# A change to a kernel

A Trainium2 kernel in raw Bass. Each change is traced through the code before it is run; then its result is given, and at the end why.

## The inputs

From the reference program:

~~~python
D_MODEL = 1024
BATCH = 1
SEQ = 1024
DEPTH = 2
POOL_WINDOWS = (2, 4, 8, 16)
N_POOL_GROUPS = 4
POOL_GROUP = D_MODEL // N_POOL_GROUPS
HEAD_DIM = 64
N_HEADS = D_MODEL // HEAD_DIM
N_KV_HEADS = 4
GROUP_SIZE = N_HEADS // N_KV_HEADS
N_BRANCH = 3
CMP_LEN = 32
CMP_STRIDE = 16
CMP_HIDDEN = 4 * HEAD_DIM
SLC_LEN = 64
N_SEL = 4
WINDOW = 256
Q_BLOCK = 128
FORCED_SCORE = 1.0e4
N_BUCKETS = 32
MAX_DISTANCE = 128
D_FF = (7 * D_MODEL) // 2
N_EXPERTS = 8
TOP_K = 2
EPS = 1e-6
NEG = -1e30
TINY = 1e-30
kernel_name = "yoco_pool_nsa_moe_hybrid"
_drawn_inputs = setup_inputs
def setup_inputs(seed: int = 0) -> dict:
    key = jax.random.key(seed)
    ks = iter(jax.random.split(key, 32))
    f32 = jnp.float32
    def nrm(shape, fan_in):
        return jax.random.normal(next(ks), shape, f32) * (fan_in ** -0.5)
    def gain(shape):
        return 1.0 + 0.05 * jax.random.normal(next(ks), shape, f32)
    n_a = DEPTH // 2
    n_b = DEPTH - n_a
    n_dense = (DEPTH + 1) // 2
    n_moe = DEPTH // 2
    HD = N_HEADS * HEAD_DIM
    return {
        "x": jax.random.normal(next(ks), (BATCH, SEQ, D_MODEL), f32),
        "rel_bias": 0.5 * jax.random.normal(next(ks), (N_BUCKETS, N_HEADS), f32),
        "norm_mix": gain((DEPTH, D_MODEL)),
        "norm_ffn": gain((DEPTH, D_MODEL)),
        "pool_w": nrm((n_a, N_POOL_GROUPS, POOL_GROUP, POOL_GROUP), POOL_GROUP),
        "pool_scale": gain((n_a, D_MODEL)),
        "norm_kv": gain((D_MODEL,)),
        "w_kv": nrm((D_MODEL, 2 * N_BRANCH * N_KV_HEADS * HEAD_DIM), D_MODEL),
        "g_k": gain((N_BRANCH, HEAD_DIM)),
        "cmp_pos": 0.1 * jax.random.normal(next(ks), (2, CMP_LEN, HEAD_DIM), f32),
        "cmp_w1": nrm((2, CMP_LEN * HEAD_DIM, CMP_HIDDEN), CMP_LEN * HEAD_DIM),
        "cmp_w2": nrm((2, CMP_HIDDEN, HEAD_DIM), CMP_HIDDEN),
        "w_qg": nrm((n_b, D_MODEL, HD + N_BRANCH * N_HEADS), D_MODEL),
        "g_q": gain((n_b, HEAD_DIM)),
        "w_o": nrm((n_b, HD, D_MODEL), HD),
        "ffn_wg": nrm((n_dense, D_MODEL, D_FF), D_MODEL),
        "ffn_wu": nrm((n_dense, D_MODEL, D_FF), D_MODEL),
        "ffn_wd": nrm((n_dense, D_FF, D_MODEL), D_FF),
        "router": nrm((n_moe, D_MODEL, N_EXPERTS), D_MODEL),
        "moe_wg": nrm((n_moe, N_EXPERTS, D_MODEL, D_FF), D_MODEL),
        "moe_wu": nrm((n_moe, N_EXPERTS, D_MODEL, D_FF), D_MODEL),
        "moe_wd": nrm((n_moe, N_EXPERTS, D_FF, D_MODEL), D_FF),
    }
def setup_inputs(seed=0):
    import zlib
    import numpy as np
    out = dict(_drawn_inputs(seed))
    spreads = {}
    factors = {'norm_kv': 2.702, 'g_k': 4.384, 'g_q': 4.023}
    for name, (base, spread) in spreads.items():
        noise = np.random.default_rng([zlib.crc32(name.encode()), seed]).standard_normal(out[name].shape)
        drawn = base * np.exp(spread * noise) if base else spread * noise
        out[name] = __import__('jax').numpy.asarray(drawn.astype(out[name].dtype))
    for name, factor in factors.items():
        out[name] = (out[name] * factor).astype(out[name].dtype)
    return out
~~~

## The kernel

This version passes the check below. Parts that the changes do not touch are left out, as marked.

~~~python
import concourse.bass as bass
from concourse import mybir
from contextlib import ExitStack, contextmanager
F32, F32R, I32, U32 = mybir.dt.float32, mybir.dt.float32r, mybir.dt.int32, mybir.dt.uint32
ALU, ACT, AX = mybir.AluOpType, mybir.ActivationFunctionType, mybir.AxisListType
SEQ, TILES, EPS = 1024, 8, 1e-6
N_GRP, GRP = 4, 256
N_EXP = 8
N_HEADS, N_KV, DH = 16, 4, 64
N_BUCKETS = 32
NEG, LOWEST = -1e30, -3.0e38
NEAR, CB = 384, 120
VEC = NEAR + 16 * 128
MAX_JOBS, JOB_COUNT_AT, WIDTH_ENDS_AT, WIDTH_COUNTS_AT = 13, 56, 56, 62
JOB_WIDTHS, LONGEST, RECORD_WORDS = (128, 224, 256, 320, 352, 384), 3, 68
# ... lines 16 to 29 left out
P = 128
D = 1024
KT = D // P
# ... lines 33 to 38 left out
DENSE_W = 512
def swiglu_jobs(nc, name, wgu, wd, jobs, n_jobs, gather, put, stores, last_base, ident, widths, ready=None, after=None, row_weights=None):
    CAP = -(-max(widths) // P)
    with ExitStack() as ctx:
        new_semaphore = ctx.enter_context(phase_semaphores(nc))
        def sb(n, shape, dt=F32):
            return ctx.enter_context(nc.sbuf_tensor(f"{name}_{n}", shape, dt))
        def sem(n):
            return new_semaphore(f"{name}_{n}")
        if ready:
            stage, gu_raw, s_gu_loaded = ready
        else:
            stage, gu_raw = sb("stage", [P, CAP, D]), [sb(f"gu_raw{r}", [P, 2 * D]) for r in range(4)]
# ... lines 52 to 55 left out
        ids = sb("ids", [P, CAP], mybir.dt.uint32)
# ... lines 57 to 61 left out
        act_gate = [sb(f"act_gate{s}", [P, CAP * P]) for s in range(2)]
        hid = [sb(f"hid{s}", [P, CAP * P]) for s in range(2)]
        hid_hi = [sb(f"hid_hi{s}", [P, GROUP, CAP * P], F32R) for s in range(2)]
        hid_lo = [sb(f"hid_lo{s}", [P, GROUP, CAP * P], F32R) for s in range(2)]
        ht_hi = sb("ht_hi", [P, KT, CAP * P], F32R)
        ht_lo = sb("ht_lo", [P, KT, CAP * P], F32R)
        yacc = sb("yacc", [P, CAP, D])
        ps = [ctx.enter_context(nc.psum_tensor(f"{name}_ps{b}", [P, 512], F32)) for b in range(8)]
        gate_ps, up_ps, y_ps = ps[0:4:2], ps[1:4:2], ps[4:8]
        s_wd_loaded = [sem(f"wd_loaded{s}") for s in range(2)]
        s_gu_hi, s_gu_lo = sem("gu_hi_done"), sem("gu_lo_done")
        s_wd_hi, s_wd_lo = sem("wd_hi_done"), sem("wd_lo_done")
        s_gate, s_gu = sem("gate_done"), sem("gu_done")
        s_silu, s_hid, s_hhi, s_hlo = sem("silu_done"), sem("hid_done"), sem("hid_hi_done"), sem("hid_lo_done")
        s_yready, s_yadded = sem("y_ready"), sem("y_added")
        s_ring_done = sem("ring_done")
        s_zeroed, s_stored, s_store_seen = sem("yacc_zeroed"), sem("y_stored"), sem("store_seen")
# ... lines 79 to 84 stand in the diff
        def field(eng, j, f, lo, hi):
            return eng.value_load(jobs[0:1, bass.ds(j * E_REC + f, 1)], min_val=lo, max_val=hi)
        def per_height(eng, j, body):
            if len(widths) == 1:
                body(-(-widths[0] // P))
                return
            height = field(eng, j, 2, 1, CAP)
# ... lines 92 to 118 left out
        def _(sp):
            def source(j):
                return field(sp, j, 0, 0, wd.shape[0] // FF - 1)
            def load_gate_up(ws, j, n, r, first=False):
                if not first:
                    sp.wait_ge(s_gu_lo, j * MT + n + (3 - RING))
                tile = n if not isinstance(n, int) or n < MT else n - MT
                sp.dma_start(gu_raw[r][:, :], wgu[bass.ds((ws * MT + tile) * P, P), :]).then_inc(s_gu_loaded[r], 16)
            def load_down(ws, j, q, b):
                sp.wait_ge(s_wd_lo, j * NG + q + 1)
                src = wd[bass.ds((ws * NG + q) * GROUP * P, GROUP * P), :]
                sp.dma_start(wd_raw[b][:, :, :], src.rearrange("(a p) d -> p a d", p=P)).then_inc(s_wd_loaded[b], 16)
# ... lines 131 to 137 stand in the diff
            with sp.Fori(0, job_count(sp)) as j:
                ws = source(j)
                with sp.Fori(0, IN_JOB // 2) as it:
                    for b in range(2):
                        load_down(ws, j, it * 2 + b, b)
                        for s in range(2):
# ... lines 144 to 151 left out
            if RING > 2:
                ended = job_count(sp)
                for r in range(2, RING):
                    sp.wait_ge(s_gu_loaded[r], gu_load_count(ended, r, r))
                    sp.sem_inc(s_ring_done, 1)
            if after:
                sp.wait_ge(s_stored, 16 * stores)
                after(sp)
        @block.gpsimd
        def _(pool):
            def clear():
                for b in range(2):
                    pool.memset(hid_hi[b][:, :, :].bitcast(F32), 0.0).then_inc(s_hid_zeroed, 1)
# ... lines 165 to 177 stand in the diff
                    unit = 12 // tiles
                    pool.wait_ge(s_yadded, j * 24 * NG + (24 * NG + unit * (2 * t + 2)))
                    pool.sem_inc(s_store_seen, 1)
                put(pool, j, base, yacc, s_stored, per_height, tile_done)
                pool.wait_ge(s_stored, j * (16 * stores) + 16 * stores)
# ... lines 183 to 189 stand in the diff
            def split(j, n, s, r):
                act.wait_ge(s_gu_loaded[r], gu_load_count(j, n, r))
                act.wait_ge(s_gu, j * MT + n + 1)
                act.copy(gu_hi[s][:, :, :, :].rearrange("p a k c -> p (a k c)"), gu_raw[r][:, :]).then_inc(s_gu_hi, 1)
            split(0, 0, 0, 0)
            tr_hi(0)
            split(0, 1, 1, 1)
            act.wait_ge(s_hid_zeroed, 4)
            def one_job(j, W):
                def job(W):
# ... lines 200 to 206 left out
                    def hidhi(N, Q, s, b):
                        act.wait_ge(s_yready, Q * 24 + 24)
                        if W == P:
                            act.wait_ge(s_hid_tr, N + 1)
                            act.copy(hid_hi[b][:, s, 0:W], up_ps[s][:, 0:W]).then_inc(s_hhi, 1)
                        else:
                            act.wait_ge(s_hid, N + 3)
                            act.copy(hid_hi[b][:, s, 0:W], hid[s][:, 0:W]).then_inc(s_hhi, 1)
                    def wdhi(q, b):
# ... lines 216 to 218 left out
                        act.copy(wd_hi[b][:, :, :], wd_raw[b][:, :, :]).then_inc(s_wd_hi, 1)
# ... lines 220 to 245 left out
                tr_hi(j + 1)
            each_width(act, one_job)
        @block.vector
        def _(dve):
            dve.sem_inc(s_hid, 2)
            dve.sem_inc(s_yadded, 24)
# ... lines 252 to 258 stand in the diff
            def split(j, n, s, r):
                dve.wait_ge(s_gu_hi, j * MT + n + 1)
                dve.tensor_tensor(gu_lo[s][:, :, :, :].rearrange("p a k c -> p (a k c)"), gu_raw[r][:, :],
                                  gu_hi[s][:, :, :, :].rearrange("p a k c -> p (a k c)"), ALU.subtract).then_inc(s_gu_lo, 1)
            split(0, 0, 0, 0)
            tr_lo(0)
            split(0, 1, 1, 1)
            dve.wait_ge(s_hid_zeroed, 4)
            def one_job(j, W):
                def job(W):
# ... lines 269 to 275 left out
                    def hidlo(N, s, b):
                        dve.wait_ge(s_hhi, N + 1)
                        dve.tensor_tensor(hid_lo[b][:, s, 0:W], up_ps[s][:, 0:W] if W == P else hid[s][:, 0:W],
                                          hid_hi[b][:, s, 0:W], ALU.subtract).then_inc(s_hlo, 1)
                    def wdlo(q, b):
                        dve.wait_ge(s_wd_hi, j * NG + q + 1)
                        dve.tensor_tensor(wd_lo[b][:, :, :], wd_raw[b][:, :, :], wd_hi[b][:, :, :], ALU.subtract).then_inc(s_wd_lo, 1)
# ... lines 283 to 301 left out
                    if row_weights:
                        base = field(dve, j, 1, 0, last_base)
                        dve.wait_ge(s_yadded, j * 24 * NG + 24)
                        dve.sem_inc(s_last_seen, 1)
                        dve.tensor_copy(row_weights[1][:, :], row_weights[0][:, bass.ds(base, LONGEST)]).then_inc(s_row_weights, 1)
# ... lines 307 to 325 left out
                        hidlo(j * MT + (MT - 1), 1, 1)
                    add_y(NG - 2)
                    tr_lo(j + 1)
                    add_y(NG - 1)
                job(W)
            each_width(dve, one_job)
        @block.tensor
# ... lines 333 to 341 stand in the diff
                    if k >= 4:
                        pe.wait_ge(s_tr_lo, j1 * KT + (k - 3))
                    for t in range(CAP):
                        last = pe.transpose(ps[k % 4][:, t * P:(t + 1) * P], stage[:, t, k * P:(k + 1) * P], ident)
                    last.then_inc(s_tr, 1)
            transpose_rows(0)
            def one_job(j, W):
                def job(W):
                    tiles = -(-W // P)
                    unit = 12 // tiles
                    def gate_up(n, s):
# ... lines 353 to 359 left out
                        for half, (out, done) in enumerate(((gate_ps[s], s_gate), (up_ps[s], s_gu))):
                            for k in range(KT):
                                pe.matmul(out[:, 0:W], gu_hi[s][:, half, k, :], ht_hi[:, k, 0:W], start=(k == 0), stop=False)
                                pe.matmul(out[:, 0:W], gu_hi[s][:, half, k, :], ht_lo[:, k, 0:W], start=False, stop=False)
                                last = pe.matmul(out[:, 0:W], gu_lo[s][:, half, k, :], ht_hi[:, k, 0:W],
                                                 start=False, stop=(k == KT - 1))
                            last.then_inc(done, 1)
                    def rows_by_weights(n, s):
                        both = gate_ps[s][:, 0:2 * P].rearrange("p (a c) -> p a c", a=2)
                        for k in range(KT):
                            pe.matmul(both, ht_hi[:, k, 0:P], gu_hi[s][:, :, k, :], start=(k == 0), stop=False)
                            pe.matmul(both, ht_lo[:, k, 0:P], gu_hi[s][:, :, k, :], start=False, stop=False)
                        pe.wait_ge(s_gu_lo, j * MT + n + 3)
                        for k in range(KT - 1):
                            pe.matmul(both, ht_hi[:, k, 0:P], gu_lo[s][:, :, k, :], start=False, stop=False)
                        for half, done in enumerate((s_gate, s_gu)):
                            pe.matmul(both[:, half, :], ht_hi[:, KT - 1, 0:P], gu_lo[s][:, half, KT - 1, :],
                                      start=False, stop=(half == 1)).then_inc(done, 1)
                    def turn_hidden(n, s):
# ... lines 379 to 381 left out
                        pe.transpose(up_ps[s][:, 0:P], hid[s][:, 0:P], ident).then_inc(s_hid_tr, 1)
# ... lines 383 to 386 left out
                    def down(q, b):
# ... lines 388 to 390 left out
                        for u in range(2 * tiles):
# ... lines 392 to 394 left out
                            for a in range(GROUP):
                                rows = slice(t * P, (t + 1) * P)
                                cols = slice(h * 512, (h + 1) * 512)
                                pe.matmul(out, hid_hi[b][:, a, rows], wd_hi[b][:, a, cols], start=(a == 0), stop=False)
                                pe.matmul(out, hid_hi[b][:, a, rows], wd_lo[b][:, a, cols], start=False, stop=False)
# ... lines 400 to 402 left out
                    pe.wait_ge(s_tr_lo, j * KT + KT)
# ... lines 404 to 417 left out
                    else:
                        pe.sem_inc(s_hid_tr, MT)
# ... lines 420 to 424 left out
class Chain:
    def __init__(self, eng, sem, base):
        self.eng, self.sem, self.base, self.n = eng, sem, base, 0
    def step(self, instruction):
        self.n += 1
        instruction.then_inc(self.sem, 1)
        self.eng.wait_ge(self.sem, self.base + self.n)
# ... lines 432 to 446 left out
def pool_mixer(nc, x, gain_mix, gain_ffn, pool_scale, pool_w, bands, x_mid, h_ffn, identity, ident, ffn_jobs, dense_jobs,
               k_gains, k_gain_dram, rel_bias, onehot, vec_dram, ffn_wgu, ready):
    NB1, NK = N_BUCKETS + 1, (2 * N_KV + 1) * DH
    stage, gu_raw, s_gu_loaded = ready
    STAGED = DENSE_W // P
    with ExitStack() as ctx:
        new_semaphore = ctx.enter_context(phase_semaphores(nc))
        def sb(n, shape, dt=F32):
            return ctx.enter_context(nc.sbuf_tensor(f"pool_{n}", shape, dt))
        def sem(n):
            return new_semaphore(f"pool_{n}")
# ... lines 458 to 474 left out
        s_small, s_gains, s_table, s_neg, s_product, s_vec_mm, s_vec_made, s_stored = (
# ... lines 476 to 483 left out
        def rows(dram, i):
            return dram[i * P:(i + 1) * P, :]
        @block.sync
        def _(sp):
            sp.dma_start(xt[0][:, :], rows(x, 0)).then_inc(s_x[0], 16)
            sp.dma_start(g_mix[:, :], broadcast_rows(gain_mix, D)).then_inc(s_g_mix, 16)
            sp.dma_start(band[:, :, :, :], bands).then_inc(s_band, 16)
            sp.dma_start(xt[1][:, :], rows(x, 1)).then_inc(s_x[1], 16)
            sp.dma_start(w[:, :, :, :], pool_w.rearrange("g (k p) d -> p g k d", p=P)).then_inc(s_w, 16)
            sp.dma_start(xt[2][:, :], rows(x, 2)).then_inc(s_x[2], 16)
            sp.dma_start(g_scale[:, :], broadcast_rows(pool_scale, D)).then_inc(s_g_scale, 16)
            sp.dma_start(g_ffn[:, :], broadcast_rows(gain_ffn, D)).then_inc(s_g_ffn, 16)
            for i in range(3, TILES):
                sp.dma_start(xt[i][:, :], rows(x, i)).then_inc(s_x[i], 16)
# ... lines 498 to 501 left out
            sp.dma_start(ident, identity).then_inc(s_small, 16)
            sp.dma_start(dense_jobs[:, :], ffn_jobs).then_inc(s_small, 16)
            def store_h(i):
                sp.wait_ge(s_hf, i + 1)
                if i >= STAGED:
                    sp.dma_start(rows(h_ffn, i), hf[(i - STAGED) % 3][:, :]).then_inc(s_hf_out[(i - STAGED) % 3], 16)
            for i in range(TILES):
                sp.wait_ge(s_mid, i + 1)
                sp.dma_start(rows(x_mid, i), mid[i % 3][:, :]).then_inc(s_mid_out[i % 3], 16)
# ... lines 511 to 515 left out
            sp.dma_start(k_gain_dram, gk[:, :]).then_inc(s_stored, 16)
            store_h(TILES - 1)
            sp.wait_ge(s_vec_made, len(spans))
            sp.dma_start(vec_dram, vec[:, :]).then_inc(s_stored, 16)
            sp.wait_ge(s_small, 32)
            sp.wait_ge(s_stored, 32)
# ... lines 522 to 525 left out
        def _(pool):
            pool.memset(minus_half[:, :], -0.5).then_inc(s_half, 1)
            pool.wait_ge(s_half, 1)
            def rstd(n, rs, ss, i, sums_made, done):
                pool.wait_ge(sums_made, i + 1)
                pool.sem_inc(s_seen, 1)
# ... lines 532 to 542 left out
        def _(act):
# ... lines 544 to 557 left out
            for i in range(TILES):
# ... lines 559 to 561 left out
                act.copy(diff[i % 2][:, :, :], d_ps[i % 2][:, :, :]).then_inc(s_diff, 1)
# ... lines 563 to 567 left out
            for n, (a, b) in enumerate(spans):
                act.wait_ge(s_vec_mm, n + 1)
                act.copy(vec[:, a:b], vec_ps[n][0:N_HEADS, 0:b - a]).then_inc(s_vec_made, 1)
# ... lines 571 to 642 left out
def project_heads(nc, x_mid, y_ffn, w_kvq, w_gate, chunk_gains, k_gain, ident, x1, qkv, kt_dram, qt_dram, gates, raw, w_lo1,
# ... lines 644 to 648 left out
    with ExitStack() as ctx:
        new_semaphore = ctx.enter_context(phase_semaphores(nc))
        def sb(n, shape, dt=F32):
            return ctx.enter_context(nc.sbuf_tensor(f"kvq_{n}", shape, dt))
        def sem(n):
            return new_semaphore(f"kvq_{n}")
# ... lines 655 to 685 left out
        def rows(dram, i):
# ... lines 687 to 698 left out
        def _(sp):
# ... lines 700 to 708 left out
            for i in range(TILES):
                sp.wait_ge(s_sum, i + 1)
                sp.dma_start(rows(x1, i), at[i % 2][:, :]).then_inc(s_x1_out[i % 2], 16)
# ... lines 712 to 741 left out
        def _(pool):
            pool.memset(minus_half[:, :], -0.5).then_inc(s_half, 1)
            pool.wait_ge(s_half, 1)
            def row_scale(i):
                pool.wait_ge(s_sq, i + 1)
                pool.sem_inc(s_seen, 1)
                row_rstd(pool, Chain(pool, s_pool, i), rs[:, i % 2:i % 2 + 1], ss[:, i % 2:i % 2 + 1], D,
                         minus_half[:, 0:1]).then_inc(s_rs, 1)
            def store(n):
                c, i = divmod(n, TILES)
                pool.wait_ge(s_out_made, n + 1)
                if c == 0:
                    pool.dma_start(rows(qkv, i)[:, 0:C], ot[n % 2]).then_inc(s_ot[n % 2], 16)
                else:
                    pool.dma_start(rows(qkv, i)[:, c * C + C // 2:(c + 1) * C], ot[n % 2][:, 0:C // 2]).then_inc(s_ot[n % 2], 16)
            def head_scale(n):
                m, k = n - TILES, head_count(n)
                pool.wait_ge(s_hsum, m + 1)
                pool.sem_inc(s_seen, 1)
# ... lines 761 to 775 left out
        def _(act):
            def load_x(i):
# ... lines 778 to 781 left out
                act.dma_start(at[i % 2][:, :], rows(x_mid, i)).then_inc(s_in[i % 2], 16)
                act.dma_start(bt[i % 2][:, :], rows(y_ffn, i)).then_inc(s_in[i % 2], 16)
# ... lines 784 to 802 left out
            def transposed_x(i):
                act.wait_ge(s_t, i + 1)
                act.copy(xt_hi[:, :, i * P:(i + 1) * P], t_ps[i % 2][:, :, :]).then_inc(s_hi, 1)
# ... lines 806 to 812 left out
            def head_hi(n):
# ... lines 814 to 820 left out
                if n < 3 * TILES:
                    act.copy(k_view(m % 2)[:, :, 0, :].bitcast(F32R), nrm_heads(m % 2, heads))
                    act.copy(k_view(m % 2)[:, :, 1, :].bitcast(F32R), nrm_heads(m % 2, heads)).then_inc(s_hhi, 1)
                else:
                    act.copy(q_view(m % 2)[:, :, 0, :].bitcast(F32R), nrm_heads(m % 2, heads)).then_inc(s_hhi, 1)
            def transposed_heads(n):
# ... lines 827 to 830 left out
                act.copy(tout[m % 2][:, :], t_ps[m % 2][:, :, :].rearrange("p k t -> p (k t)")).then_inc(s_tout_made, 1)
# ... lines 832 to 871 left out
        def _(dve):
# ... lines 873 to 881 left out
            def low_x(i):
                dve.wait_ge(s_hi, i + 1)
                dve.tensor_tensor(xt_lo[:, :, i * P:(i + 1) * P], t_ps[i % 2][:, :, :], xt_hi[:, :, i * P:(i + 1) * P],
                                  ALU.subtract).then_inc(s_lo, 1)
            def weight_lo(c, k):
                dve.wait_ge(s_whi, c * KT + k + 1)
                dve.scalar_tensor_tensor(out=w_lo[c % 2][:, k, :], in0=raw[k // HK][:, k % HK, :], scalar=gains[:, c, k:k + 1],
                                         in1=w_hi[c % 2][:, k, :], op0=ALU.mult, op1=ALU.subtract).then_inc(s_wlo, 1)
            def gate_weight_lo(k):
                dve.wait_ge(s_gate_hi, k + 1)
                dve.scalar_tensor_tensor(out=gate_lo[:, k, :], in0=gate_w[:, k, :], scalar=gains[:, NC, k:k + 1],
                                         in1=gate_hi[:, k, :], op0=ALU.mult, op1=ALU.subtract).then_inc(s_gate_lo, 1)
            def copy_raw(n):
# ... lines 895 to 899 left out
                dve.sem_inc(s_free, 1)
# ... lines 901 to 904 left out
            def scale_heads(n):
# ... lines 906 to 912 left out
                dve.sem_inc(s_free, 1)
                if n < 3 * TILES:
                    dve.tensor_tensor(nrm_heads(s, heads), nrm_heads(s, heads), kg[:, n // TILES - 1:n // TILES, :].to_broadcast([P, heads, DH]), ALU.mult).then_inc(s_norm, 1)
                else:
                    dve.sem_inc(s_norm, 1)
# ... lines 918 to 922 left out
            def head_lo(n):
# ... lines 924 to 926 left out
                if n < 3 * TILES:
                    dve.tensor_tensor(k_view(s)[:, :, 2, :].bitcast(F32R), nrm_heads(s, heads), k_view(s)[:, :, 0, :], ALU.subtract)
                    dve.tensor_tensor(k_view(s)[:, :, 3, :].bitcast(F32R), nrm_heads(s, heads), k_view(s)[:, :, 0, :],
                                      ALU.subtract).then_inc(s_hlo, 1)
                else:
                    dve.tensor_tensor(q_view(s)[:, :, 1, :].bitcast(F32R), nrm_heads(s, heads), q_view(s)[:, :, 0, :],
                                      ALU.subtract).then_inc(s_hlo, 1)
# ... lines 934 to 1049 left out
def compress_keys(nc, zrow, first_w1, pos, w1, w2, kc_gain, ident, kct, vc, load_q):
    NBL = 64
    with ExitStack() as ctx:
        new_semaphore = ctx.enter_context(phase_semaphores(nc))
        def sb(n, shape, dt=F32):
            return ctx.enter_context(nc.sbuf_tensor(f"cmp_{n}", shape, dt))
        def sem(n):
            return new_semaphore(f"cmp_{n}")
# ... lines 1058 to 1075 left out
        s_tr, s_zt, s_blk, s_h, s_hid, s_o, s_fin = (sem(n) for n in ("tr", "zt", "blk", "h", "hid", "o", "fin"))
# ... lines 1077 to 1081 left out
        def _(sp):
# ... lines 1083 to 1086 left out
            for z in range(2):
                sp.wait_ge(s_tr, (z + 1) * N_KV)
# ... lines 1089 to 1098 left out
        def _(act):
            act.dma_start(w1_one[:, :, :], w1[1].rearrange("(l p) n -> p l n", p=P)).then_inc(s_w1, 16)
            for z in range(2):
                for g in range(N_KV):
                    act.wait_ge(s_tr, z * N_KV + g + 1)
                    act.copy(zt[z][:, g, 0:MP], t_ps[g][:, :]).then_inc(s_zt, 1)
# ... lines 1105 to 1109 left out
            for a in range(2):
                act.copy(kst[:, :, a, :], kc[:, :, :]).then_inc(s_st, 1)
            act.wait_ge(s_ktr, 1)
            for g in range(N_KV):
                for copy in range(2):
                    act.copy(kct[:, g, copy * NBL:(copy + 1) * NBL], t_ps[g][:, 0:NBL]).then_inc(s_fin, 1)
# ... lines 1116 to 1141 left out
        def _(pe):
            for z in range(2):
                for g in range(N_KV):
# ... lines 1145 to 1148 left out
                    last.then_inc(s_tr, 1)
            for z in range(2):
                for l in range(16):
# ... lines 1152 to 1162 left out
                    else:
                        pe.wait_ge(s_h, z * 2 + 2)
                        pe.sem_inc(s_h_step, 1)
# ... lines 1166 to 1187 left out
def attend(nc, qkv, kt_dram, qt, load_q, s_q, ot, s_ot_out, kt, kct, vc, gates, win, cmpb, sel_const, row_valid, ident, ot_dram, first_sum, shared,
           first_out_weights):
    with ExitStack() as ctx:
        new_semaphore = ctx.enter_context(phase_semaphores(nc))
        def sb(n, shape, dt=F32):
            return ctx.enter_context(nc.sbuf_tensor(f"att_{n}", shape, dt))
        def sem(n):
            return new_semaphore(f"att_{n}")
        R = N_HEADS // N_KV
        NBL, NSB = 64, 16
# ... lines 1198 to 1212 left out
        s_ps = [ctx.enter_context(nc.psum_tensor(f"att_s{s}", [P, SEQ], F32)) for s in range(2)]
# ... lines 1214 to 1221 left out
        s_tr, s_pt, s_pv, s_oevac = (sem(n) for n in ("tr", "pt", "pv", "oevac"))
# ... lines 1223 to 1248 left out
        def _(sp):
# ... lines 1250 to 1258 left out
            for u in range(4 * TILES):
# ... lines 1260 to 1268 left out
                if u == 4 * (TILES - 1):
                    sp.wait_ge(s_tr, first_pt[u])
# ... lines 1271 to 1314 left out
        def _(act):
            def copy_pt(m):
                act.wait_ge(s_tr, m + 1)
                if m >= 4:
                    act.wait_ge(s_pv, m - 3)
                rows = NBL if m in first_pt else P
                act.copy(pt[m % 4][0:rows, :, :], t_ps[m % 2][0:rows, :, :]).then_inc(s_pt, 1)
# ... lines 1322 to 1326 left out
            def copy_out(u):
# ... lines 1328 to 1330 left out
                act.copy(ot[u % 2][:, :, :], o_ps[u % 2][:, 0:2 * P].rearrange("p (a q) -> p a q", a=2)).then_inc(s_oevac, 1)
# ... lines 1332 to 1365 left out
        def _(dve):
# ... lines 1367 to 1383 left out
            def cmp_bias(i, g):
                n = cmp_step(i, g)
                dve.wait_ge(s_scores, n + 1)
                if i >= 2 and g == 0:
                    dve.wait_ge(s_tr, first_pt[4 * (i - 1) - 1] + 1)
# ... lines 1389 to 1394 left out
            def cmp_less(i):
                pc = p_cmp[i % 2]
                dve.tensor_tensor(pc[:, :, :], pc[:, :, :], bc(c_min[:, :], NBL), ALU.subtract).then_inc(s_cready, 1)
# ... lines 1398 to 1427 left out
            def select_blocks(i):
# ... lines 1429 to 1432 left out
                dve.tensor_scalar(sel[i % 2][:, :, :], pick[:, :, :], 1.0, NEG, ALU.subtract, ALU.mult).then_inc(s_sel, 1)
                dve.wait_ge(s_sel, i - 1)
            def add_bias(u, b):
# ... lines 1436 to 1438 left out
                ps = s_ps[n % 2]
                dve.wait_ge(s_scores, n + 1)
                if u >= 2 and b == 0:
                    dve.wait_ge(s_tr, first_pt[u - 1])
# ... lines 1443 to 1503 left out
        def _(pe):
# ... lines 1505 to 1531 left out
            def transpose_p(m):
# ... lines 1533 to 1549 left out
                last.then_inc(s_tr, 1)
            def values(m):
# ... lines 1552 to 1559 left out
                rows = NBL if branch == "cmp" else P
# ... lines 1561 to 1587 left out
def project_out(nc, ot_rows, w_o, x1, gain, router_gain, router, ident, x2_rows, h_rows, consts, before, token_ids, jobs, slot_ids, slot_to,
# ... lines 1589 to 1592 left out
    with ExitStack() as ctx:
        new_semaphore = ctx.enter_context(phase_semaphores(nc))
        def sb(n, shape, dt=F32):
            return ctx.enter_context(nc.sbuf_tensor(f"out_{n}", shape, dt))
        def sem(n):
            return new_semaphore(f"out_{n}")
# ... lines 1599 to 1611 left out
        ids, ids_f = sb("ids", [P, TILES], I32), sb("ids_f", [P, TILES])
        top, hit, low, rest = sb("top", [P, 2, TILES]), sb("hit", [P, N_EXP]), sb("low", [P, 1]), sb("rest", [P, N_EXP])
# ... lines 1614 to 1635 left out
        s_in, s_one, s_r_made, s_both, s_ahead, s_apart, s_ratio, s_pos, s_slot, s_hot, s_ids, s_total, s_spare, s_taken = (
            sem(n) for n in ("in", "one", "r_made", "both", "ahead", "apart", "ratio", "pos", "slot", "hot", "ids", "total", "spare", "taken"))
        s_x2_out, s_h_out = [sem(f"x2_out{s}") for s in range(3)], [sem(f"h_out{s}") for s in range(2)]
        block = ctx.enter_context(nc.Block())
        def rows(dram, i):
# ... lines 1641 to 1645 left out
        def _(sp):
# ... lines 1647 to 1653 left out
            def load_x(i):
                if i >= 2:
                    sp.wait_ge(s_x2, 2 * (i - 1))
                sp.dma_start(xt[i % 2][:, :], rows(x1, i)).then_inc(s_x[i % 2], 16)
# ... lines 1658 to 1672 left out
            sp.dma_start(ids[:, :], token_ids).then_inc(s_in, 16)
            for i in range(TILES):
                sp.wait_ge(s_x2, 2 * (i + 1))
                sp.dma_start(rows(x2_rows, i), x2[i % 3][:, :]).then_inc(s_x2_out[i % 3], 16)
# ... lines 1677 to 1680 left out
                sp.dma_start(rows(h_rows, i), ht[i % 2][:, :]).then_inc(s_h_out[i % 2], 16)
# ... lines 1682 to 1686 left out
        def _(pool):
# ... lines 1688 to 1690 left out
            pool.memset(slot_ids[:, SLOT_TILES:SLOT_TILES + LONGEST], 0).then_inc(s_spare, 1)
            pool.memset(slot_to[:, SLOT_TILES:SLOT_TILES + LONGEST], SEQ).then_inc(s_spare, 1)
            pool.memset(slot_weights[:, SLOT_TILES:SLOT_TILES + LONGEST], 0.0).then_inc(s_spare, 1)
# ... lines 1694 to 1696 left out
            def slots_hot(i):
                pool.wait_ge(s_slot, i + 1)
                if i >= 2:
                    pool.wait_ge(s_ids, i - 1)
# ... lines 1701 to 1707 left out
            for i in range(TILES):
                pool.wait_ge(s_sq, i + 1)
                pool.sem_inc(s_seen, 1)
# ... lines 1711 to 1715 left out
        def _(act):
            def weights_hi(n):
                c, half = divmod(n, 2)
                act.wait_ge(s_w[n], 16)
                act.copy(w_hi[:, c, half * HK:(half + 1) * HK, :], w_raw[n][:, :, :]).then_inc(s_whi, 1)
            def rows_hi(i):
# ... lines 1722 to 1724 left out
                act.copy(ot_hi[i % 2][:, :, :], ot[i % 2][:, :, :]).then_inc(s_othi, 1)
            def turned(i):
                for half in range(2):
# ... lines 1728 to 1731 left out
                    act.copy(xT[i % 2][:, ks, :], t_ps[:, ks, :]).then_inc(s_xT, 1)
# ... lines 1733 to 1755 left out
        def _(dve):
            chain = Chain(dve, s_chain, 0)
            def weights_lo(n):
# ... lines 1759 to 1761 left out
                dve.tensor_tensor(w_lo[part], w_raw[n][:, :, :], w_hi[part], ALU.subtract).then_inc(s_wlo, 1)
            def rows_lo(i):
                dve.wait_ge(s_othi, i + 1)
                dve.tensor_tensor(ot_lo[i % 2][:, :, :], ot[i % 2][:, :, :], ot_hi[i % 2][:, :, :], ALU.subtract).then_inc(s_otlo, 1)
# ... lines 1766 to 1782 left out
            def choose(i):
# ... lines 1784 to 1798 left out
                dve.tensor_tensor(apart[:, i:i + 1], top[:, 1, i:i + 1], top[:, 0, i:i + 1], ALU.subtract).then_inc(s_apart, 1)
                dve.wait_ge(s_ahead, i + 1)
            def place_rows(i):
                dve.wait_ge(s_pos, i + 1)
                dve.tensor_tensor(place[:, :], pos_ps, const("base"), ALU.add).then_inc(s_taken, 1)
# ... lines 1804 to 1875 left out
            dve.wait_ge(s_ids, TILES)
# ... lines 1877 to 1883 left out
        def _(pe):
# ... lines 1885 to 1925 left out
            def slot_tokens(i):
# ... lines 1927 to 1930 left out
                product.then_inc(s_ids, 1)
# ... lines 1932 to 1953 left out
def trunk(nc, x, onehot, rel_bias, gain_mix0, gain_ffn0, gain_ffn1, pool_w, pool_scale, chunk_gains, w_kvq, w_gate, k_gains,
          cmp_pos, cmp_w1, cmp_w2, w_o, ffn_wgu, ffn_wd, router_gain, router, moe_wgu, moe_wd, bands, identity, win_mask,
          sel_const, row_valid, route_const, before, token_ids, ffn_jobs, out):
    def dram(name, shape, dt=F32):
        return nc.dram_tensor(name, shape, dt, kind="Internal").ap()
    x_mid, h_ffn, y_ffn, x1 = (dram(n, [SEQ, D]) for n in ("x_mid", "h_ffn", "y_ffn", "x1"))
    qkv = dram("qkv", [SEQ, 6 * 512])
    qt_dram = dram("qt", [SEQ, N_HEADS * P])
    kt_dram = dram("kt_rows", [SEQ, 2 * N_KV * 2 * P])
    bias_vec = dram("bias_vec_rows", [N_HEADS, VEC])
    ot_dram = dram("ot_rows", [P, KT, SEQ])
    h_moe = dram("h_moe", [SEQ, D])
    with ExitStack() as whole:
        def sb(stack, name, shape, dt=F32):
            return stack.enter_context(nc.sbuf_tensor(name, shape, dt))
        ident_t = sb(whole, "ident", [P, P])
        ident = ident_t[:, :]
        dense_jobs = sb(whole, "dense_jobs", [1, 64], I32)
        k_gain_dram = dram("k_gain_dram", [1, (2 * N_KV + 1) * DH])
        ot, s_ot_out = [sb(whole, f"att_ot{s}", [P, 2, P]) for s in range(2)], [nc.alloc_semaphore(f"ot_out{s}") for s in range(2)]
        first_sum, shared = sb(whole, "first_sum", [P, 2 * D]), sb(whole, "shared", [P, 2 * D])
        s_gu_first = [nc.alloc_semaphore(f"gu_first{s}") for s in range(2)]
        s_x_first, s_raw_first, s_wo_first = (nc.alloc_semaphore(n) for n in ("x_first", "raw_first", "wo_first"))
        fore = whole.enter_context(ExitStack())
        ready = (sb(fore, "first_rows", [P, DENSE_W // P, D]), [sb(fore, f"first_gu{s}", [P, 2 * D]) for s in range(2)], s_gu_first)
        pool_mixer(nc, x, gain_mix0, gain_ffn0, pool_scale, pool_w, bands, x_mid, h_ffn, identity, ident, ffn_jobs, dense_jobs,
                   k_gains, k_gain_dram, rel_bias, onehot, bias_vec, ffn_wgu, ready)
        def first_sum_inputs(sp):
            sp.dma_start(first_sum[:, 0:D], x_mid[0:P, :]).then_inc(s_x_first, 16)
            sp.dma_start(first_sum[:, D:2 * D], y_ffn[0:P, :]).then_inc(s_x_first, 16)
            sp.dma_start(shared[:, :], w_kvq[0:P, 0:2 * D]).then_inc(s_raw_first, 16)
        def first_out_weights(sp):
# ... lines 1986 to 1992 stand in the diff
                tile_done(t, tiles)
                pool.dma_start(y_ffn[bass.ds((base + t) * P, P), :], yacc[:, t, :]).then_inc(s_stored, 16)
        swiglu_jobs(nc, "ffn", ffn_wgu, ffn_wd, dense_jobs, SEQ // DENSE_W, dense_rows, dense_store, DENSE_W // P, (SEQ - DENSE_W) // P, ident,
                    (DENSE_W,), ready, first_sum_inputs)
        fore.close()
        with ExitStack() as att:
# ... lines 1999 to 2009 left out
            with ExitStack() as early:
# ... lines 2011 to 2013 left out
                def compress_inputs(sp, done):
                    for z in range(2):
                        rows = qkv[:, z * 256:(z + 1) * 256].rearrange("(m p l) (g d) -> p m g l d", p=P, l=2, d=DH)
                        for m in range(SEQ // 2 // P):
                            for l in range(2):
                                sp.dma_start(zrow[z][:, m, :, l, :], rows[:, m, :, l, :]).then_inc(done, 16)
# ... lines 2020 to 2023 left out
                project_heads(nc, x_mid, y_ffn, w_kvq, w_gate, chunk_gains, k_gain_dram[:, 0:2 * N_KV * DH], ident, x1, qkv,
# ... lines 2025 to 2027 left out
                compress_keys(nc, zrow, first_w1, cmp_pos, cmp_w1, cmp_w2, k_gain_dram[:, 2 * N_KV * DH:(2 * N_KV + 1) * DH],
                              ident, kct, vc, load_q)
            kt = sb(att, "kt", [P, 2 * N_KV, 2, SEQ], F32R)
            attend(nc, qkv, kt_dram, qt, load_q, s_q, ot, s_ot_out, kt, kct, vc, gates, win, cmpb, sel_const, row_valid, ident, ot_dram, first_sum, shared,
                   first_out_weights)
        jobs = sb(whole, "jobs", [1, RECORD_WORDS], I32)
        slot_ids, slot_to = (sb(whole, n, [P, SLOT_TILES + LONGEST], U32) for n in ("slot_ids", "slot_to"))
        slot_weights = sb(whole, "slot_weights", [P, SLOT_TILES + LONGEST])
        job_to, job_weights = sb(whole, "job_to", [P, LONGEST], U32), sb(whole, "job_weights", [P, LONGEST])
        project_out(nc, ot_dram, w_o, x1, gain_ffn1, router_gain, router, ident, out, h_moe, route_const, before, token_ids, jobs,
                    slot_ids, slot_to, slot_weights, shared, s_wo_first, s_ot_out)
        def expert_rows(pool, j, base, stage, ids, s_ids, s_rows):
            pool.tensor_copy(ids[:, :], slot_ids[:, bass.ds(base, LONGEST)]).then_inc(s_ids, 1)
            pool.wait_ge(s_ids, j + 1)
# ... lines 2042 to 2051 stand in the diff
            pool.sem_inc(s_put_seen, 1)
            def add_tiles(tiles):
                for t in range(tiles):
                    tile_done(t, tiles)
                    pool.indirect_dma_start(out=out, out_offset=bass.IndirectOffsetOnAxis(ap=job_to[:, t:t + 1], axis=0),
# ... lines 2057 to 2063 stand in the diff
_INS = ["x", "onehot", "rel_bias", "gain_mix0", "gain_ffn0", "gain_ffn1", "pool_w", "pool_scale", "chunk_gains", "w_kvq", "w_gate",
        "k_gains", "cmp_pos", "cmp_w1", "cmp_w2", "w_o", "ffn_wgu", "ffn_wd", "router_gain", "router", "moe_wgu", "moe_wd", "bands",
        "identity", "win_mask", "sel_const", "row_valid", "route_const", "before", "token_ids", "ffn_jobs"]
def rel_bucket(dist):
    import math
    import numpy as np
    n = np.maximum(dist, 0)
# ... lines 2071 to 2074 left out
def shape_constants():
# ... lines 2076 to 2103 left out
    e3 = LONGEST * N_EXP
    route = {
        "down": N_EXP - np.arange(N_EXP), "base": SEQ * np.arange(N_EXP), "record": np.arange(MAX_JOBS + 1), "index": np.arange(e3),
        "skip": np.tile(JOB_WIDTHS[-1] * np.arange(LONGEST), N_EXP), "limit": np.repeat((0, *JOB_WIDTHS[:-1]), e3),
        "code": 4096 * np.repeat(np.arange(N_EXP), LONGEST)
        + 16 * (TILES * np.repeat(np.arange(N_EXP), LONGEST) + np.tile(JOB_WIDTHS[-1] // P * np.arange(LONGEST), N_EXP)),
# ... lines 2110 to 2163 left out
~~~

## The check

Each version is built for the chip and then run in the instruction-level simulator with its race detector on. The run must end, and the outputs must be finite and agree with the reference within bounds. A version can fail by a data race, a semaphore race, a deadlock, NaN or inf, wrong values, a read of memory that it has not written, or a refusal by the build. The simulator fills memory that was never written with NaN and refuses most reads of bytes that still belong to an earlier tile.

## Change 1, to the kernel above

~~~diff
--- before.py
+++ after.py
@@ -79,6 +79,8 @@
         s_ids, s_rows, s_hid_zeroed = sem("ids_loaded"), sem("rows_loaded"), sem("hid_zeroed")
         s_hid_tr, s_row_weights, s_last_seen = sem("hid_turned"), sem("row_weights"), sem("last_seen")
         s_tr, s_tr_hi, s_tr_lo = sem("tr_done"), sem("tr_hi_done"), sem("tr_lo_done")
+        s_first_rows = [sem(f"first_rows{t}") for t in range(CAP)]
+        s_first_tr, s_first_hi, s_first_lo = sem("first_turned"), sem("first_hi"), sem("first_lo")
         block = ctx.enter_context(nc.Block())
         def job_count(eng):
             return n_jobs if isinstance(n_jobs, int) else eng.value_load(n_jobs, min_val=2, max_val=MAX_JOBS)
@@ -131,7 +133,8 @@
             if not ready:
                 first = source(0)
                 load_gate_up(first, 0, 0, 0, first=True)
-                sp.wait_ge(s_rows, 16 * CAP)
+                for t in range(CAP):
+                    sp.wait_ge(s_first_rows[t], 16)
                 for r in range(1, RING):
                     load_gate_up(first, 0, r, r, first=True)
             IN_JOB = NG - RING // 2
@@ -165,13 +168,16 @@
                     pool.memset(hid_lo[b][:, :, :].bitcast(F32), 0.0).then_inc(s_hid_zeroed, 1)
             def fetch(j):
                 base = field(pool, j, 1, 0, last_base)
-                gather(pool, j, base, stage, ids, s_ids, s_rows)
+                gather(pool, j, base, stage, ids, s_ids, s_first_rows if not ready and isinstance(j, int) else [s_rows] * CAP)
             if not ready:
                 fetch(0)
             clear()
             with pool.Fori(0, job_count(pool)) as j:
                 pool.memset(yacc[:, :, :], 0.0).then_inc(s_zeroed, 1)
-                pool.wait_ge(s_tr, j * KT + KT)
+                if ready:
+                    pool.wait_ge(s_tr, j * KT + KT)
+                else:
+                    pool.wait_ge(s_tr_lo, j * KT + KT)
                 fetch(j + 1)
                 base = field(pool, j, 1, 0, last_base)
                 def tile_done(t, tiles):
@@ -183,7 +189,16 @@
                 pool.sem_inc(s_store_seen, 1)
         @block.scalar
         def _(act):
+            def first_hi():
+                for t in range(CAP):
+                    rows = slice(t * P, (t + 1) * P)
+                    for k in range(KT):
+                        act.wait_ge(s_first_tr, t * KT + k + 1)
+                        act.copy(ht_hi[:, k, rows], ps[k][:, rows]).then_inc(s_first_hi, 1)
             def tr_hi(j1):
+                if not ready and isinstance(j1, int):
+                    first_hi()
+                    return
                 for k in range(KT):
                     act.wait_ge(s_tr, j1 * KT + (k + 1))
                     act.copy(ht_hi[:, k, :], ps[k % 4][:, 0:CAP * P]).then_inc(s_tr_hi, 1)
@@ -252,7 +267,17 @@
             dve.sem_inc(s_gu_lo, 2)
             dve.sem_inc(s_wd_lo, 2)
             dve.sem_inc(s_hlo, 2)
+            def first_lo():
+                for t in range(CAP):
+                    rows = slice(t * P, (t + 1) * P)
+                    for k in range(KT):
+                        dve.wait_ge(s_first_hi, t * KT + k + 1)
+                        low = dve.tensor_tensor(ht_lo[:, k, rows], ps[k][:, rows], ht_hi[:, k, rows], ALU.subtract)
+                        low.then_inc(s_first_lo if t + 1 < CAP else s_tr_lo, 1)
             def tr_lo(j1):
+                if not ready and isinstance(j1, int):
+                    first_lo()
+                    return
                 for k in range(KT):
                     dve.wait_ge(s_tr_hi, j1 * KT + (k + 1))
                     dve.tensor_tensor(ht_lo[:, k, :], ps[k % 4][:, 0:CAP * P], ht_hi[:, k, :], ALU.subtract).then_inc(s_tr_lo, 1)
@@ -333,9 +358,19 @@
         def _(pe):
             pe.sem_inc(s_gu, 2)
             pe.sem_inc(s_yready, 48)
+            def transpose_first():
+                for t in range(CAP):
+                    pe.wait_ge(s_first_rows[t], 16)
+                    for k in range(KT):
+                        if t:
+                            pe.wait_ge(s_first_lo, (t - 1) * KT + k + 1)
+                        pe.transpose(ps[k][:, t * P:(t + 1) * P], stage[:, t, k * P:(k + 1) * P], ident).then_inc(s_first_tr, 1)
             def transpose_rows(j1):
+                if not ready and isinstance(j1, int):
+                    transpose_first()
+                    return
                 if not ready:
-                    pe.wait_ge(s_rows, j1 * 16 * CAP + 16 * CAP)
+                    pe.wait_ge(s_rows, j1 * 16 * CAP)
                 elif not isinstance(j1, int):
                     pe.wait_ge(s_rows, j1 * 16 * CAP)
                 for k in range(KT):
@@ -1986,7 +2021,7 @@
             sp.dma_start(shared[:, :], w_o[0:P, 0:2 * D]).then_inc(s_wo_first, 16)
         def dense_rows(pool, j, base, stage, ids, s_ids, s_rows):
             for t in range(DENSE_W // P):
-                pool.dma_start(stage[:, t, :], h_ffn[bass.ds((base + t) * P, P), :]).then_inc(s_rows, 16)
+                pool.dma_start(stage[:, t, :], h_ffn[bass.ds((base + t) * P, P), :]).then_inc(s_rows[t], 16)
         def dense_store(pool, j, base, yacc, s_stored, per_height, tile_done):
             tiles = DENSE_W // P
             for t in range(tiles):
@@ -2042,10 +2077,9 @@
             pool.sem_inc(s_ids_seen, 1)
             for t in range(LONGEST):
                 pool.indirect_dma_start(out=stage[:, t, :], out_offset=None, in_=h_moe,
-                                        in_offset=bass.IndirectOffsetOnAxis(ap=ids[:, t:t + 1], axis=0)).then_inc(s_rows, 16)
+                                        in_offset=bass.IndirectOffsetOnAxis(ap=ids[:, t:t + 1], axis=0)).then_inc(s_rows[t], 16)
         s_ids_seen = nc.alloc_semaphore("ids_seen")
         s_taken, s_put_seen = (nc.alloc_semaphore(f"moe_{n}") for n in ("taken", "put_seen"))
-        spare = dram("spare", [LONGEST, LONGEST])
         def add_to_output(pool, j, base, yacc, s_stored, per_height, tile_done):
             pool.tensor_copy(job_to[:, :], slot_to[:, bass.ds(base, LONGEST)]).then_inc(s_taken, 1)
             pool.wait_ge(s_taken, j + 1)
@@ -2057,7 +2091,7 @@
                                             in_=yacc[:, t, :], in_offset=None, bounds_check=SEQ - 1, oob_is_err=False,
                                             compute_op=ALU.add).then_inc(s_stored, 16)
                 for t in range(tiles, LONGEST):
-                    pool.dma_start(spare[t:t + 1, :], ident_t[0:1, 0:LONGEST]).then_inc(s_stored, 16)
+                    pool.sem_inc(s_stored, 16)
             per_height(pool, j, add_tiles)
         swiglu_jobs(nc, "moe", moe_wgu, moe_wd, jobs, jobs[0:1, JOB_COUNT_AT:JOB_COUNT_AT + 1], expert_rows, add_to_output, LONGEST,
                     SLOT_TILES - 2, ident, JOB_WIDTHS, row_weights=(slot_weights, job_weights))
~~~

### Trace

**Step 1. The hunks.**
- Semaphores: adds `s_first_rows` (CAP of them), `s_first_tr`, `s_first_hi` and `s_first_lo` to both `swiglu_jobs` calls.
- Sync: without `ready`, the wait on `s_rows` becomes CAP waits on `s_first_rows[t]`.
- Gpsimd: `fetch` passes a list of semaphores; the wait before `fetch(j + 1)` without `ready` moves from `s_tr` to `s_tr_lo`.
- Scalar: `first_hi` copies `ps[k]` into `ht_hi`; `tr_hi(0)` diverts to it without `ready`.
- Vector: `first_lo` fills `ht_lo` and signals `s_first_lo`, or `s_tr_lo` for the last tile.
- Tensor: `transpose_first` uses all eight banks; `transpose_rows(0)` diverts to it; the later `s_rows` target falls by one job.
- `dense_rows` and `expert_rows` increment `s_rows[t]`.
- `spare` goes; its filler DMAs become `pool.sem_inc(s_stored, 16)`.

**Step 2. Lists and indices.** The dense call has widths `(512,)`, so CAP = 4, and `dense_rows` indexes t = 0..3 of `[s_rows] * CAP`. The expert call has max 384, so CAP = 3 = LONGEST, and `expert_rows` indexes 0..2. Both are in range. In the dense call `ready` is set, so `fetch` always yields the shared `s_rows`. In the expert call `fetch(0)` has an int and gets the three separate semaphores, while `fetch(j + 1)` carries a loop register and gets `s_rows`.

**Step 3. Row counts in the expert call.** Does anything still expect job 0 on `s_rows`? `fetch(0)` puts 16 on each `s_first_rows[t]`, met by `pe.wait_ge(s_first_rows[t], 16)` and by the sync waits. `fetch(1)` brings `s_rows` to 48. The tensor wait for job 1 is now `j1 * 16 * CAP` = 48, and for job 2 it is 96. Those targets match. The shift was made here because job 0 no longer feeds `s_rows`.

**Step 4. The first transposes and their PSUM banks.** Trip t = 0: the tensor engine writes columns 0..127 of `ps[0]` to `ps[7]`, taking `s_first_tr` from 1 to 8. The scalar engine waits t*8+k+1, copies bank k and raises `s_first_hi`. The vector engine waits for the same index, so its read of bank k follows the scalar read. Trip t = 1, k = 0: `pe.wait_ge(s_first_lo, 1)`, so both readers have left bank 0. Trip t = 2, k = 7: the target is 16, and `s_first_lo` gets 8 each from t = 0 and t = 1, which is 16. The last tile puts 8 on `s_tr_lo`.

The Trainium skill's page on PSUM says any two engines in one bank and quadrant collide even at different columns. Here each bank passes from the tensor engine to scalar to vector and back, so none do. The gate products that reuse the banks stand behind `pe.wait_ge(s_tr_lo, j * KT + KT)`, 8 for job 0. The operands keep the kinds used before: fp32 PSUM reads by scalar and vector, with one PSUM input on the vector instruction.

**Step 5. Which counters did job 0 feed before, and which now?** Formerly job 0 gave 8 to `s_tr` (`last.then_inc(s_tr, 1)`), 8 to `s_tr_hi` and 8 to `s_tr_lo`. In the expert call it now gives 8 to `s_first_tr` twenty-four times over in ones (24 in all), 24 to `s_first_hi`, 16 to `s_first_lo` and 8 to `s_tr_lo`. The first figure is better stated plainly: `s_first_tr` ends at 24. After job 0 the standing values are `s_tr` = 0, `s_tr_hi` = 0 and `s_tr_lo` = 8.

The gpsimd wait was moved to `s_tr_lo`, target 8 at j = 0, so `fetch(1)` does go out. Do the other users of `s_tr` and `s_tr_hi` still fit?

**Step 6. Job 1, by hand.** `tr_hi(j + 1)` at j = 0 has a register argument, so it takes the ordinary path, with this line unchanged: `act.wait_ge(s_tr, j1 * KT + (k + 1))`. At k = 0 the target is 9.

On the tensor engine the ordinary path of `transpose_rows(1)` runs k = 0, 1, 2, 3, putting `s_tr` at 4. At k = 4 it meets `pe.wait_ge(s_tr_lo, j1 * KT + (k - 3))`, target 9. `s_tr_lo` stands at 8.

The ninth increment would come from `tr_lo(1)` on the vector engine, which waits `s_tr_hi` >= 9 while that semaphore stands at 0. `s_tr_hi` would come from the scalar engine, which waits `s_tr` >= 9 while that stands at 4. So tensor waits for vector, vector for scalar, and scalar for tensor. Even with the tensor engine free to finish all eight, `s_tr` would reach only 8 and the scalar engine would remain blocked.

**Step 7. Can something supply the missing eight?** The openings of the three engine bodies are printed. Vector pre-increments `s_hid`, `s_yadded`, `s_gu_lo`, `s_wd_lo` and `s_hlo`; tensor pre-increments `s_gu` and `s_yready`; the scalar body starts with the helper definitions. None touches `s_tr` or `s_tr_hi`. The body of `each_width` and some loop lines are left out, but the diff does not change them. In the version before, job 0 supplied exactly the 8 these targets count, and the dense call still relies on that. The loop index starts at 0: the dense form waits `j1 * 16 * CAP` for its first fetched job, which is j1 = 1. `tr_hi(j + 1)` follows every job, and the job count is at least 2 by `min_val=2`, so job 1 is always reached.

**Step 8. The dense call.** With `ready` set, none of the three diversions is taken and `s_tr` still receives job 0's eight. It runs as before, so the program reaches the expert phase.

**Step 9. The filler increments.** Could `pool.sem_inc(s_stored, 16)` let a wait pass early? The wait `j * (16 * stores) + 16 * stores` needs all of 48 per job, so every real store must have landed as well. The amount is an ordinary engine increment, like `dve.sem_inc(s_yadded, 24)`. Besides, in job 0 `tile_done` needs `s_yadded` counts from the last group. On the vector engine `add_y(NG - 1)` stands after `tr_lo(j + 1)`, which never returns, so no expert store is issued before the stall.

**Step 10. Weighing.** The new transposes, row semaphores and dense path close. The offset of eight in `s_tr` and `s_tr_hi` does not, and it holds on every schedule in the first expert job. No race or bad read was found ahead of it. The forecast is a run that stalls with tensor, scalar and vector waiting on one another while turning the rows of expert job 1.

Verdict before the run: it deadlocks (chance of passing: 4 in 100).

### Result

The version deadlocked.

~~~text
DeadlockException: Deadlock detected!
simulate(): machine quiescent with 13 timeline(s) still parked — deadlock:
  Core 0: PE waits for DVE, DVE waits for ACT, ACT waits for PE.
  The program has branches, so an instruction said to be still to come may never run.
  Core 0: PE is stuck at I-21101 (Matmult, kernel.py:380): moe_tr_lo_done (Sem142) is 8 and must be >= 9. DVE I-18247 (TensorTensor, kernel.py:283) would add 1, but DVE is stuck at it; 47 more instructions would add to it.
  Core 0: DVE is stuck at I-18247 (TensorTensor, kernel.py:283): moe_tr_hi_done (Sem141) is 0 and must be >= 9. ACT I-16340 (TensorCopy, kernel.py:204) would add 1, but ACT is stuck at it; 47 more instructions would add to it.
  Core 0: ACT is stuck at I-16340 (TensorCopy, kernel.py:204): moe_tr_done (Sem140) is 4 and must be >= 9. PE I-21086 (Matmult, kernel.py:380) adds 1 on each pass of its loop, and PE is stuck in that loop at I-21101; 47 more inst
~~~

## Trying a fix

Steps 5 to 7 found it. The (cut) message agrees: PE needs `moe_tr_lo_done` 9, has 8; DVE needs `moe_tr_hi_done` 9, has 0; ACT needs `moe_tr_done` 9, has 4. Job 0's last tile must again feed `s_tr` and `s_tr_hi`, as it already feeds `s_tr_lo`.

~~~diff
--- before.py
+++ after.py
@@ -194,6 +194,10 @@
                     rows = slice(t * P, (t + 1) * P)
                     for k in range(KT):
-                        act.wait_ge(s_first_tr, t * KT + k + 1)
-                        act.copy(ht_hi[:, k, rows], ps[k][:, rows]).then_inc(s_first_hi, 1)
+                        if t + 1 < CAP:
+                            act.wait_ge(s_first_tr, t * KT + k + 1)
+                        else:
+                            act.wait_ge(s_tr, k + 1)
+                        high = act.copy(ht_hi[:, k, rows], ps[k][:, rows])
+                        high.then_inc(s_first_hi if t + 1 < CAP else s_tr_hi, 1)
             def tr_hi(j1):
                 if not ready and isinstance(j1, int):
@@ -272,5 +276,8 @@
                     rows = slice(t * P, (t + 1) * P)
                     for k in range(KT):
-                        dve.wait_ge(s_first_hi, t * KT + k + 1)
+                        if t + 1 < CAP:
+                            dve.wait_ge(s_first_hi, t * KT + k + 1)
+                        else:
+                            dve.wait_ge(s_tr_hi, k + 1)
                         low = dve.tensor_tensor(ht_lo[:, k, rows], ps[k][:, rows], ht_hi[:, k, rows], ALU.subtract)
                         low.then_inc(s_first_lo if t + 1 < CAP else s_tr_lo, 1)
@@ -365,5 +372,6 @@
                         if t:
                             pe.wait_ge(s_first_lo, (t - 1) * KT + k + 1)
-                        pe.transpose(ps[k][:, t * P:(t + 1) * P], stage[:, t, k * P:(k + 1) * P], ident).then_inc(s_first_tr, 1)
+                        turned = pe.transpose(ps[k][:, t * P:(t + 1) * P], stage[:, t, k * P:(k + 1) * P], ident)
+                        turned.then_inc(s_first_tr if t + 1 < CAP else s_tr, 1)
             def transpose_rows(j1):
                 if not ready and isinstance(j1, int):
~~~

Job 0's last tile leaves 8 on `s_tr`, `s_tr_hi` and `s_tr_lo`, so job 1's targets 9 to 16 can be met. Each increment rides on a transpose, copy or subtraction, so no count runs ahead of its data. The first tiles end with 16 on their own counters, as waited for. The remaining risk is the untried store path, where `pool.sem_inc(s_stored, 16)` shares a semaphore with DMAs, and left-out lines. A pass is likely. Chance of passing: 84 in 100.

The patched version stopped with an error in the simulator.

~~~text
RuntimeError: Attempt to update semaphore #132 moe_y_stored but it's being used by a software dma
~~~

### A second try, on top of the first

The first fault is gone: a filler belongs to a store path that step 9 places after job 1's turned rows. Another fault now shows, which the stall hid. Semaphore 132, `moe_y_stored`, is `s_stored` of the expert call. `pool.indirect_dma_start` adds 16 to it per stored tile as a software DMA; `pool.sem_inc(s_stored, 16)`, set in by the change, updates the same semaphore from the engine, and the simulator refuses that. Step 9 took the amount for an ordinary engine increment. The wait needs `16 * stores`, 48 per job, so a job with one or two tiles must have 32 or 16 more, and from DMAs. A second semaphore would leave the cumulative `s_stored` target dependent on every earlier height. The filler DMA and its `spare` tensor supply them; no other printed `sem_inc` names a semaphore that a printed DMA increments.

~~~diff
--- before.py
+++ after.py
@@ -2089,4 +2089,5 @@
         s_ids_seen = nc.alloc_semaphore("ids_seen")
         s_taken, s_put_seen = (nc.alloc_semaphore(f"moe_{n}") for n in ("taken", "put_seen"))
+        spare = dram("spare", [LONGEST, LONGEST])
         def add_to_output(pool, j, base, yacc, s_stored, per_height, tile_done):
             pool.tensor_copy(job_to[:, :], slot_to[:, bass.ds(base, LONGEST)]).then_inc(s_taken, 1)
@@ -2100,5 +2101,5 @@
                                             compute_op=ALU.add).then_inc(s_stored, 16)
                 for t in range(tiles, LONGEST):
-                    pool.sem_inc(s_stored, 16)
+                    pool.dma_start(spare[t:t + 1, :], ident_t[0:1, 0:LONGEST]).then_inc(s_stored, 16)
             per_height(pool, j, add_tiles)
         swiglu_jobs(nc, "moe", moe_wgu, moe_wd, jobs, jobs[0:1, JOB_COUNT_AT:JOB_COUNT_AT + 1], expert_rows, add_to_output, LONGEST,
~~~

Every update of `s_stored` is again a DMA completion, 48 per job, in the form that passed before the change. Job-to-job writes of `spare` are separated by the wait for all 48. The separate row semaphores, the eight-bank first transposes and the repaired counters stay. What remains is a fault in later jobs or at the end of the phase that neither run reached; the counts there now equal the old ones, so a pass is likely. Chance of passing: 90 in 100.

The patched version passed the check.

The run confirms the repaired counters and the filler DMAs together; the patched version was not run on a chip. It cures both faults: the last tile's own transposes and copies feed the old counters, and only DMAs raise `s_stored`. It gives up the removal of `spare` and its filler DMAs. Lowering the later printed `s_tr` and `s_tr_hi` targets by `KT` in the expert call would be another place to mend the first fault; that was not run. The second try's "the counts there now equal the old ones" leaves out `s_rows`, whose count and printed tensor target in the expert call both stay one job lower.

## Why change 1 failed

The rule comes from the code: a target cumulative over jobs needs every increment that it counts. Before the change, job 0 took the ordinary path too and supplied its `KT` on each counter.

The second rule comes from the simulator's refusal: a semaphore that a software DMA is using may not be updated by an engine. The Trainium skill's page on DMA likewise says to dedicate a semaphore to DMA. Before the change, filler DMAs made up the count.

A chip would hang on the first fault too, since nothing else could raise these semaphores; the Trainium skill's page on debugging hangs names unsatisfiable semaphore waits as a cause. Not run on a chip.

The trace in hindsight. The forecast was right, and step 6 decided it.

One false phrase, in step 5: "8 to `s_first_tr` twenty-four times over in ones". It is 3 tiles times 8 increments of 1, which is 24; the next sentence corrects it.

Step 7 rests partly on the left-out `each_width` for the loop's start; the stalls at 9 bear it out. Step 8 is settled, since the stall is in the `moe_` semaphores. Step 4's bank order holds in the patched version, which keeps it and passed.

Step 9 missed a fault. It asked only whether a wait could pass early, and took "an ordinary engine increment" like that on `s_yadded` as its pattern. No printed DMA raises `s_yadded`, while software DMAs raise `s_stored`, and the run of the first try was refused there. Its argument that the stall comes before any expert store is borne out: the refusal showed only once the stall was gone.

To carry over. When the first trip of a job loop is moved to new semaphores, list every later wait whose cumulative target counted that trip's increments on the old ones, on each engine, and check that each still gets them or has its target lowered by as many, as change 1 did for `s_rows`. When a DMA's increment is replaced by an engine's, check also what else raises that semaphore.
